# A change to a kernel

A Trainium2 kernel in raw Bass. Each change is traced through the code before it is run; then its result is given, and at the end why.

## The inputs

From the reference program:

~~~python
D_MODEL = 1024
BATCH = 1
SEQ = 256
DEPTH = 1
N_BRANCH = 4
BRANCH_W = D_MODEL // 4
POOL_WINDOWS = (2, 4, 8, 16)
POOL_GROUPS = len(POOL_WINDOWS)
POOL_GW = BRANCH_W // POOL_GROUPS
SG_HEADS = 4
SG_CHUNK = 128
SG_HD = BRANCH_W // SG_HEADS
CONV_WIDTH = 31
ATT_HEADS = 4
ATT_HD = BRANCH_W // ATT_HEADS
ATT_BLOCK = 128
COL_SIZES = (
    BRANCH_W,
    2 * BRANCH_W,
    2 * BRANCH_W,
    BRANCH_W,
    BRANCH_W,
    BRANCH_W,
    ATT_HEADS,
    N_BRANCH * D_MODEL,
)
COL_TOTAL = int(sum(COL_SIZES))
COL_SPLITS = tuple(int(i) for i in np.cumsum(COL_SIZES)[:-1])
N_EXPERTS = 64
TOP_K = 6
N_GROUPS = 8
TOPK_GROUPS = 4
EXPERT_FF = 256
SHARED_FF = 256
ROUTE_SCALE = 2.5
MOE_CHUNK = 128
EPS = 1e-6
N_MOD = 6
kernel_name = "hybrid_pool_sgmlp_conformer_fox_moe_adaln"
_drawn_inputs = setup_inputs
def setup_inputs(seed: int = 0) -> dict:
    key = jax.random.key(seed)
    ks = jax.random.split(key, 32)
    f32 = jnp.float32
    n = lambda i, shape: jax.random.normal(ks[i], shape, dtype=f32)
    L, D, E = DEPTH, D_MODEL, N_EXPERTS
    return {
        "x": n(0, (BATCH, SEQ, D)),
        "c": n(1, (BATCH, D)),
        "w_in": n(2, (L, D, COL_TOTAL)) * D ** -0.5,
        "b_f": 3.0 + 0.5 * n(3, (L, ATT_HEADS)),
        "pool_w": n(4, (L, POOL_GROUPS, POOL_GW, POOL_GW)) * POOL_GW ** -0.5,
        "pool_scale": 1.0 + 0.1 * n(5, (L, BRANCH_W)),
        "sg_ln_g": 1.0 + 0.1 * n(6, (L, BRANCH_W)),
        "sg_ln_b": 0.02 * n(7, (L, BRANCH_W)),
        "sg_w": n(8, (L, SG_HEADS, SG_CHUNK, SG_CHUNK)) * (0.5 * SG_CHUNK ** -0.5),
        "sg_b": 1.0 + 0.1 * n(9, (L, SG_HEADS, SG_CHUNK)),
        "conv_w": n(10, (L, CONV_WIDTH, BRANCH_W)) * CONV_WIDTH ** -0.5,
        "conv_b": 0.02 * n(11, (L, BRANCH_W)),
        "conv_ln_g": 1.0 + 0.1 * n(12, (L, BRANCH_W)),
        "conv_ln_b": 0.02 * n(13, (L, BRANCH_W)),
        "w_branch": n(14, (L, N_BRANCH, BRANCH_W, D)) * BRANCH_W ** -0.5,
        "w_out": n(15, (L, D, D)) * D ** -0.5,
        "mix_norm_g": 1.0 + 0.1 * n(16, (L, D)),
        "ffn_norm_g": 1.0 + 0.1 * n(17, (L, D)),
        "ada_w": n(18, (L, D, N_MOD * D)) * (0.5 * D ** -0.5),
        "ada_b": 0.02 * n(19, (L, N_MOD * D)),
        "router_w": n(20, (L, D, E)) * D ** -0.5,
        "router_bias": 0.01 * n(21, (L, E)),
        "exp_w1": n(22, (L, E, D, EXPERT_FF)) * D ** -0.5,
        "exp_w3": n(23, (L, E, D, EXPERT_FF)) * D ** -0.5,
        "exp_w2": n(24, (L, E, EXPERT_FF, D)) * EXPERT_FF ** -0.5,
        "shared_w1": n(25, (L, D, SHARED_FF)) * D ** -0.5,
        "shared_w3": n(26, (L, D, SHARED_FF)) * D ** -0.5,
        "shared_w2": n(27, (L, SHARED_FF, D)) * SHARED_FF ** -0.5,
        "final_norm_g": 1.0 + 0.1 * n(28, (D,)),
    }
def setup_inputs(seed=0):
    import zlib
    import numpy as np
    out = dict(_drawn_inputs(seed))
    spreads = {}
    factors = {'sg_ln_g': 3.095, 'sg_ln_b': 26.535, 'conv_b': 3.527, 'conv_ln_b': 3.761}
    for name, (base, spread) in spreads.items():
        noise = np.random.default_rng([zlib.crc32(name.encode()), seed]).standard_normal(out[name].shape)
        drawn = base * np.exp(spread * noise) if base else spread * noise
        out[name] = __import__('jax').numpy.asarray(drawn.astype(out[name].dtype))
    for name, factor in factors.items():
        out[name] = (out[name] * factor).astype(out[name].dtype)
    return out
~~~

## The kernel

This version passes the check below. Parts that the changes do not touch are left out, as marked.

~~~python
from contextlib import ExitStack
import concourse.bass as bass
from concourse import mybir
F32 = mybir.dt.float32
I32 = mybir.dt.int32
F32R = mybir.dt.float32r
ALU = mybir.AluOpType
ACT = mybir.ActivationFunctionType
AX = mybir.AxisListType.X
P = 128
D = 1024
T = 256
# ... lines 13 to 67 left out
CONST = {"ident": 128, "upper": 128, "strict": 128, "ones": 256,
# ... lines 69 to 86 left out
def decoder_layer(nc, a, out):
    with ExitStack() as ctx:
        def sb(name, shape, dt=F32):
            return ctx.enter_context(nc.sbuf_tensor(name, shape, dt))
# ... lines 91 to 107 left out
        ring = sb("ring", [P, SLOTS, UNIT])
        const_misc = sb("const_misc", [P, C_W + M_W])
        const, misc = const_misc[:, 0:C_W], const_misc[:, C_W:C_W + M_W]
        shared_w2 = const_misc[:, C_W + M_W - UNIT:]
        x_sb = sb("x_sb", [P, TB, D])
        h2_hT = sb("h2_hT", [P, 4 * D])
        hT = h2_hT[:, 2 * D:].rearrange("p (k t) -> p k t", k=KD)
        xg = h2_hT[:, :].rearrange("p (m k s) -> p m k s", m=GROUP, k=KD)
        router = sb("router", [P, KD, E])
        r_bias = sb("r_bias", [P, E])
        part2 = sb("part2", [P, 2, 512])
        ssq = sb("ssq", [P, 8])
        rstd = sb("rstd", [P, 16])
        stats = sb("stats", [P, TB, 6])
        mv = sb("mv", [P, TB, 2])
        need = sb("need", [P, TB])
        wsum = sb("wsum", [P, TB])
        most = sb("most", [P, 3])
        over = sb("over", [P, 3])
        n_pass = sb("n_pass", [P, 1], I32)
        top8 = sb("top8", [P, TB, 8])
# ... lines 129 to 144 left out
        reg3 = sb("reg3", [P, 2 * D])
# ... lines 146 to 149 left out
        reg4 = sb("reg4", [P, 2 * D])
# ... lines 151 to 169 left out
            glu = c6(2, PAD + T)
            conv = c6(2, T)
            sq_c = c6(2, T)
            sig_c = c6(2, T)
            mean_c, rs_c = sig_c[:, 0, :], sig_c[:, 1, :]
            zp = c6(2, PP + T)
            pooled = c6(2, T)
            sig = c6(LAG + 2, 2 * T)
            gb = c6(2 * T)
            logit = sig[:, 0:2, 0:384]
            f_tiles = sig[:, 0, 0:T]
            v_sb = sig[:, 2, :].rearrange("p (b c) -> p b c", b=TB)
            par = early("par", [P, P_W])
            crep = early("crep", [P, KD, 32])
            csig = early("csig", [P, KD])
            cact = early("cact", [P, KD])
            ada_c = early("ada_c", [P, 4, 4])
            a_c = early("a_c", [P, KD])
            s_c = early("s_c", [P, KD])
            nmax = early("nmax", [P, HEADS, 2])
            psum_p = early("psum_p", [P, HEADS, 2])
            rden = early("rden", [P, HEADS, 2])
            fz = sig[0:HEADS, 3:5, :].rearrange("p a t -> p (a t)")[:, 0:3 * T].rearrange("p (r t) -> p r t", r=3)
        y_part = [sb(f"y_part{i}", [P, D], F32R) for i in range(2)]
        take = sb("take", [P, 2, GROUP, TB, 2 * CAP], F32R)
        give = sb("give", [P, 2, P], F32R)
        gate_parts = sb("gate_parts", [P, TB, 2, E], F32R)
        turner = sb("turner", [P, 2, P + 8], F32R)
        turned = const[:, C_AT["inv"]:C_AT["inv"] + 4 * P].rearrange("p (r j s) -> p r j s", r=2, j=2)
        h_part = [sb(f"h_part{i}", [P, TB, KD, P], F32R) for i in range(2)]
        hid_s = router[:, :, :].rearrange("p k e -> p (k e)").rearrange("p (t f) -> p t f", t=TB)
        sc_T = turned[:, 0, :, :]
        def gathered_at(parity, m, k):
            return xg[:, k // 2, k % 2 * GROUP + m, :] if parity else xg[:, m, k % 2 * GROUP + k // 2, :]
# ... lines 204 to 209 stand in the diff
        flat2 = part2[:, :, :].rearrange("p m n -> p (m n)")
        cr = carver(flat2, 2 * 512)
        score, sel, gt, eq = cr(TB, E), cr(TB, E), cr(TB, E), cr(TB, E)
        pre, picked, gates = cr(TB, E), cr(TB, E), cr(TB, E)
        cm = carver(gate_m, D)
        top = cm(TB, GROUPS, 8)
        gs, gt_g, eq_g, pre_g = (cm(TB, GROUPS) for _ in range(4))
        hidT_s = x_sb[:, 0, 0:4 * P].rearrange("p (b j t) -> p b j t", b=TB, j=2)
        spare_half = [gate_m, flat2]
        spare_w1 = scale_f.rearrange("p (k f) -> p k f", f=FF)
        ch = carver(shift_f, D)
        sg1, th, hid = ch(FF), ch(FF), ch(FF)
# ... lines 222 to 228 stand in the diff
        B_SCORE = [0, 1]
        B_SHARED = [7, 4]
        landed = [sem(f"landed{s}") for s in range(SLOTS)]
        w13_landed = [sem(f"w13_landed{r}") for r in range(RING_PAIRS)]
        w13_low = [sem(f"w13_low{r}") for r in range(RING_PAIRS)]
        w13_half = sem("w13_half")
        spare_landed = sem("spare_landed")
        w2_landed = [sem(f"w2_landed{r}") for r in range(RING_PAIRS)]
        w13_used = [sem(f"w13_used{r}") for r in range(RING_PAIRS)]
        w2_used = [sem(f"w2_used{r}") for r in range(RING_PAIRS)]
        names = """x_in const_in par_in misc_in late_in bias_in v_step a_step p_step
            final_in c_sig c_rep x_sq x_var x_rstd xn_done xT_done ada_done ada_read col_done acc_step ac_done h_done
            unit_done g_top f_half f_tiled f_done f_read exp_f cum_done cum_rows  conv_done
            q_done k_done tv_done sigv_done v_var v_rstd vn_done tu_done sigu_done
            sgw_done sg_done sg_y pooled_done pool_mm pool_y zero_done
            csum_done conv_c cvar_done conv_var conv_rstd conv_n conv_sig conv_y
            logits_done logit_done exp_done prob_done pT_done pT_read av_done av_y
            gb_done merged_done branch_done acc_done cast_done cast_read out_mm
            x2_done x2_sq x2_var x2_rstd h2_done h2T_done h2T_read
            part_done rest_done sc_half sc_read sc_mm score_done picked_done rank_done npass_done sh_done sh_sig sh_hid sh_T sh_TT sw2_in
            take_built pair_gates gate_mm slot_gated gathered gath_read first_read sig1_done th_done hid_done turn_done turn_read
            sw2_gated x2_top give_read y0_done y_gated y_top y_low y_high pos_next sum_done x3_sq x3_var x3_rstd last_scaled last_done fin_done stored""".split()
        S = {n: sem(n) for n in names}
        unit_read = [sem(f"unit_read{b}") for b in range(2)]
        def cn(name, lo=0, hi=None):
            at = C_AT[name]
            return const[:, at + lo:at + (CONST[name] if hi is None else hi)]
        def pr(name, lo=0, hi=None):
            at = P_AT[name]
            return par[:, at + lo:at + (PARAM[name] if hi is None else hi)]
        ident = cn("ident")
        def unit(u):
            return ring[:, SLOT[u], :]
        def linker(eng, s):
# ... lines 263 to 281 left out
        def used_up(u):
            kind, i = u
            return {"ada": (S["ada_done"], i + 1) if i < N_EARLY else (S["acc_done"], i - N_EARLY + 1), "mix": (S["unit_done"], i + 1), "gate": (S["unit_done"], 9 + i),
# ... lines 285 to 290 left out
        def _(sp):
            sp.dma_start(x_sb[:, :, :], a["x"][0].rearrange("(b p) d -> p b d", p=P)).then_inc(S["x_in"], 16)
            for u in UNITS:
# ... lines 294 to 296 left out
                dst = unit(u)
                if len(src.shape) == 3:
                    dst = dst.rearrange("p (k n) -> p k n", k=src.shape[1])
                sp.dma_start(dst, src).then_inc(landed[SLOT[u]], 16)
            def load_13(r, e, w, it, cols=slice(0, UNIT)):
                sp.dma_start(ring[:, 6 * r + 2 * e + w, cols],
                             w13_src[w][bass.ds(it * (2 * RING_PAIRS) + (2 * r + e), 1), :, cols].rearrange("e p n -> (e p) n"))\
                  .then_inc(w13_low[r] if cols == LOW else w13_landed[r], 16)
            def load_2(r, e, it):
                sp.dma_start(ring[:, 6 * r + 4 + e, :],
                             w2_src[bass.ds(it * (2 * RING_PAIRS) + (2 * r + e), 1)].rearrange("e p n -> (e p) n"))\
# ... lines 308 to 330 left out
            for r in range(RING_PAIRS):
# ... lines 332 to 335 left out
                if r:
                    sp.wait_ge(S["acc_done"], N_GATE)
# ... lines 338 to 354 left out
            passes = sp.value_load(n_pass[0:1, 0:1], min_val=1, max_val=MAX_PASS)
            with sp.Fori(BODIES - 1, passes * BODIES) as b:
                load_body(b, b % BODIES)
            sp.wait_ge(w13_used[0], passes * STEPS)
            sp.dma_start(final_g, a["final_norm_g"].rearrange("(o d) -> o d", o=1).partition_broadcast(P)).then_inc(S["final_in"], 16)
            for k in range(4):
                sp.wait_ge(*[(S["fin_done"], k + 1), (S["last_done"], 1)][k == 3])
                tb, hf = 1 - k // 2, k % 2
                sp.dma_start(out[0, tb * P:(tb + 1) * P, hf * 512:(hf + 1) * 512],
                             h2[:, tb, hf * 512:(hf + 1) * 512]).then_inc(S["stored"], 16)
            sp.wait_ge(S["stored"], 64)
        @block.gpsimd
        def _(pool):
            link = linker(pool, S["p_step"])
            link(pool.memset(glu[:, :, 0:PAD], 0.0))
            def fill(t, value, count):
                pool.memset(t, value).then_inc(S["zero_done"], 1)
                pool.wait_ge(S["zero_done"], count)
            fill(zp[:, :, 0:PP], 0.0, 1)
            pool.wait_ge(S["ada_done"], N_EARLY)
            pool.dma_start(misc, a["misc"]).then_inc(S["misc_in"], 16)
            pool.dma_start(const[:, C_EARLY:], a["const"][:, C_EARLY:]).then_inc(S["misc_in"], 16)
            pool.dma_start(router[:, :, :], a["router_w"][0].rearrange("(p k) e -> p k e", k=KD)).then_inc(S["late_in"], 16)
            pool.dma_start(r_bias[:, :], a["router_bias"][0:1, :].partition_broadcast(P)).then_inc(S["late_in"], 16)
            fill(w2s[:, :, 0:PP], 0.0, 2)
            fill(w4s[:, :, 0:PP], 0.0, 3)
            fill(w8s[:, 0:PP], 0.0, 4)
            pool.wait_ge(S["xT_done"], 2 * KD)
            fill(qa[HD:KA, :, :], 1.0, 5)
            fill(ka[HD:KA, :, :], 1.0, 6)
            pool.wait_ge(S["sg_y"], 1)
            pool.wait_ge(S["pool_mm"], 1)
            pool.dma_start(shared_w2, a["shared_w2"][0].rearrange("(p j) d -> p (j d)", j=2)).then_inc(S["sw2_in"], 16)
            pool.wait_ge(S["pT_done"], HEADS)
            pool.wait_ge(S["av_done"], 1)
# ... lines 390 to 395 stand in the diff
        @block.scalar
        def _(act):
            link = linker(act, S["a_step"])
            act.dma_start(par[:, :], a["par"]).then_inc(S["par_in"], 16)
            act.dma_start(const[:, 0:C_EARLY], a["const"][:, 0:C_EARLY]).then_inc(S["const_in"], 16)
            act.wait_ge(S["par_in"], 16)
            act.activation(csig[:, :], pr("c"), ACT.Sigmoid).then_inc(S["c_sig"], 1)
            act.wait_ge(S["x_in"], 16)
            for tb in range(TB):
                link(act.activation(junk[:, :], x_sb[:, tb, :], ACT.Square, accum_out=ssq[:, tb:tb + 1]))
            act.activation(ssq[:, 2:4], ssq[:, 0:2], ACT.Copy, scale=1.0 / D).then_inc(S["x_sq"], 1)
            act.wait_ge(S["x_var"], 1)
            act.activation(rstd[:, 2:4], rstd[:, 0:2], ACT.Sqrt).then_inc(S["x_rstd"], 1)
            for i in range(4):
                act.wait_ge(S["ada_done"], 2 * i + 2)
                act.activation(part[:, i, :], bank[i][:, :], ACT.Copy).then_inc(S["ada_read"], 1)
                if i % 2:
                    act.wait_ge(S["xT_done"], 2 * KD)
                    act.wait_ge(S["ac_done"], i + 1)
                    for k in (2 * i, 2 * i + 1):
                        act.activation(hT[:, k, :], bank[4 + k // 2][:, (k % 2) * 256:(k % 2 + 1) * 256], ACT.Identity,
                                       bias=s_c[:, k:k + 1], scale=a_c[:, k:k + 1]).then_inc(S["h_done"], 1)
            def read_unit(i):
                act.wait_ge(S["unit_done"], i + 1)
            def ub(i):
                return bank[B_UNIT[i % 2]]
            read_unit(0)
            act.activation(sig_c[:, 0, :], bank[B_UNIT_0[0]][:, 0:T], ACT.Sigmoid).then_inc(S["g_top"], 1)
            act.activation(sig_c[:, 1, :], bank[B_UNIT_0[1]][:, 0:T], ACT.Sigmoid).then_inc(unit_read[0], 1)
            read_unit(2)
            act.wait_ge(S["f_half"], 1)
            act.activation(f_tiles[:, :], bank[7][:, 0:T], ACT.Copy).then_inc(S["f_tiled"], 1)
            act.wait_ge(S["zero_done"], 6)
            for h in range(HEADS):
# ... lines 430 to 582 left out
        def _(dve):
# ... lines 584 to 611 left out
            for h in range(HEADS):
                dve.tensor_tensor(sgw[:, h, :], sgw[:, h, :], cn("upper"), ALU.mult).then_inc(S["sgw_done"], 1)
# ... lines 614 to 628 left out
            dve.tensor_tensor_scan(fz[:, 0, :], const[0:HEADS, C_AT["ones"]:C_AT["ones"] + T], fz[:, 2, :], 0.0,
# ... lines 630 to 645 left out
            def accumulate(i):
# ... lines 647 to 649 left out
                acc = part2[:, m % 2, :]
                dve.wait_ge(landed[SLOT[u]], 16 * (FILLS[u] + 1))
                if half == 0 and m >= 2:
                    dve.wait_ge(S["cast_done"], m - 1)
# ... lines 654 to 662 left out
                dve.sem_inc(S["acc_done"], 1)
            conv_taps(0, CONV_FIRST)
            def mask_and_max(h):
# ... lines 666 to 668 left out
                dve.tensor_tensor(logit[:, h % 2, :], bank[4 + h][:, 0:384], cn("mask"), ALU.add)\
# ... lines 670 to 711 left out
            inv = cn("inv").rearrange("p (j t) -> p j t", j=2)
# ... lines 713 to 725 left out
            link(dve.tensor_tensor(zu[:, :, :], zu[:, :, :], tu[:, :, :], ALU.mult))
            conv_taps(CONV_FIRST + 4, TAPS)
            dve.wait_ge(S["sg_done"], 1)
            link(dve.tensor_tensor(tu[:, :, :], bank[5][:, :].rearrange("p (j t) -> p j t", j=2), sg_bias[:, :, :], ALU.add))
            dve.tensor_tensor(y[:, 1, :, :], tu[:, :, :], zu[:, :, :], ALU.mult).then_inc(S["sg_y"], 1)
            dve.wait_ge(S["pool_mm"], 1)
            for j in range(2):
                dve.tensor_scalar(y[:, 0, j, :], bank[6][:, j * T:(j + 1) * T], pr("pool_scale", j, j + 1), None, ALU.mult)\
                   .then_inc(S["pool_y"], 1)
            def conv_norm_1():
                dve.wait_ge(S["csum_done"], 1)
                link(dve.tensor_scalar(mean_c[:, :], bank[7][:, 0:T], 1.0 / BW, None, ALU.mult))
                for j in range(2):
                    link(dve.tensor_tensor(conv[:, j, :], conv[:, j, :], mean_c[:, :], ALU.subtract))
                dve.tensor_tensor(sq_c[:, :, :], conv[:, :, :], conv[:, :, :], ALU.mult).then_inc(S["conv_c"], 1)
            def conv_norm_2():
                dve.wait_ge(S["cvar_done"], 1)
                link(dve.tensor_scalar(rs_c[:, :], bank[6][:, 0:T], 1.0 / BW, EPS, ALU.mult, ALU.add))
                dve.reciprocal(rs_c[:, :], rs_c[:, :]).then_inc(S["conv_var"], 1)
            def merge(g):
                dc, n = g // 4, g % 4
                dve.wait_ge(unit_read[g % 2], g // 2 + 5)
                dve.wait_ge(S["branch_done"], g + 1)
                dst = merged[:, 2 * dc:2 * dc + 2, :].rearrange("p k t -> p (k t)")
                o = dst if n == 0 else gb[:, :]
                if n and 3 * dc + n > 1:
                    dve.wait_ge(S["merged_done"], 3 * dc + n - 1)
                dve.tensor_tensor(o, bank[4 + g % 2][:, :], sig[:, g % (LAG + 2), :], ALU.mult).then_inc(S["gb_done"], 1)
                if n:
                    dve.wait_ge(S["gb_done"], g + 1)
                    dve.tensor_tensor(dst, dst, gb[:, :], ALU.add).then_inc(S["merged_done"], 1)
            def cast_out(m):
                cols = slice((m % 2) * 512, (m % 2 + 1) * 512)
                dst = [gate_m, scale_b, shift_f, gate_f][m // 2][:, cols]
# ... lines 760 to 766 stand in the diff
                                                   op0=ALU.add, op1=ALU.mult)
                ins.then_inc(S["cast_read"], 1)
            conv_norm_1()
            accumulate(0)
            conv_norm_2()
            accumulate(1)
            dve.wait_ge(S["conv_rstd"], 1)
            for j in range(2):
                link(dve.tensor_tensor(conv[:, j, :], conv[:, j, :], mean_c[:, :], ALU.mult))
                dve.tensor_scalar(conv[:, j, :], conv[:, j, :], pr("conv_g", j, j + 1), pr("conv_beta", j, j + 1),
                                  ALU.mult, ALU.add).then_inc(S["conv_n"], 1)
            dve.wait_ge(S["conv_sig"], 1)
            dve.tensor_tensor(y[:, 2, :, :], conv[:, :, :], sq_c[:, :, :], ALU.mult).then_inc(S["conv_y"], 1)
            for g in range(N_GATE):
                merge(g)
                if g % 2 and g >= 3:
                    cast_out((g - 3) // 2)
                if g + AHEAD < N_GATE - 2:
                    accumulate(g + AHEAD)
            accumulate(N_GATE - 2)
            accumulate(N_GATE - 1)
            def residual_2(k):
                tb, cols = k // 2, slice((k % 2) * 512, (k % 2 + 1) * 512)
                dve.wait_ge(S["out_mm"], k + 1)
                if k == 0:
                    dve.wait_ge(S["cast_read"], 6)
                if k:
                    dve.wait_ge(S["x2_done"], k)
                link(dve.tensor_tensor(gb[:, :], bank[OUT_BANK[k]][:, :], gate_m[:, cols], ALU.mult))
                dve.tensor_tensor(x_sb[:, tb, cols], x_sb[:, tb, cols], gb[:, :], ALU.add).then_inc(S["x2_done"], 1)
                dve.wait_ge(S["x2_done"], k + 1)
                link(dve.tensor_tensor(h2[:, tb, cols], x_sb[:, tb, cols], scale_f[:, cols], ALU.mult))
            def norm_2(tb):
                dve.wait_ge(S["x2_sq"], 2 * tb + 2)
# ... lines 801 to 817 left out
            def pick(tb, vals, n, k, m_gt, m_eq, m_pre):
# ... lines 819 to 824 left out
                link(dve.tensor_tensor_scan(m_pre, cn("ones", 0, n), m_eq, 0.0, ALU.mult, ALU.add))
# ... lines 826 to 840 left out
                pick(tb, sel[:, tb, :], E, TOPK, picked[:, tb, :], eq[:, tb, :], pre[:, tb, :]).then_inc(S["picked_done"], 1)
            iota = cn("iota").unsqueeze(1).to_broadcast([P, 2, CAP])
            iota_2 = cn("iota").unsqueeze(1).unsqueeze(1).to_broadcast([P, TB, 2, CAP])
            def place(tb):
                dve.wait_ge(S["rank_done"], tb + 1)
                ranks = bank[B_SCORE[tb]][:, 256:256 + 2 * E]
                link(dve.scalar_tensor_tensor(out=pos[:, tb, :], in0=ranks[:, 0:E], scalar=1.0, in1=picked[:, tb, :],
                                              op0=ALU.add, op1=ALU.mult))
                link(dve.tensor_scalar(pos[:, tb, :], pos[:, tb, :], -1.0, None, ALU.add))
                for m in range(GROUP):
                    pp = pos[:, tb, 2 * m:2 * m + 2].unsqueeze(2).to_broadcast([P, 2, CAP])
                    dve.tensor_tensor(take[:, 0, m, tb, :].rearrange("p (e s) -> p e s", e=2), iota, pp, ALU.is_equal)\
                       .then_inc(S["take_built"], 1)
                link(dve.tensor_reduce(most[:, tb:tb + 1], ranks[:, E:2 * E], AX, ALU.max))
            def passes_needed():
                link(dve.tensor_reduce(most[:, 2:3], most[:, 0:2], AX, ALU.max))
                link(dve.tensor_tensor(over[:, :], most[:, 2:3].to_broadcast([P, 3]), cn("thr"), ALU.is_gt))
                link(dve.tensor_reduce(most[:, 2:3], over[:, :], AX, ALU.add))
                dve.tensor_scalar(n_pass[:, :], most[:, 2:3], 1.0, None, ALU.add).then_inc(S["npass_done"], 1)
            def build(m, first, before):
                sl = slice(first, first + 2) if isinstance(first, int) else bass.ds(first, 2)
                if not isinstance(first, int):
                    dve.wait_ge(S["pos_next"], before)
                pp = pos[:, :, sl].unsqueeze(3).to_broadcast([P, TB, 2, CAP])
                dve.tensor_tensor(take[:, m // GROUP, m % GROUP, :, :].rearrange("p t (e s) -> p t e s", e=2), iota_2, pp,
                                  ALU.is_equal).then_inc(S["take_built"], 2)
                dve.wait_ge(S["take_built"], before * 2 + 2)
                dve.tensor_scalar(pos[:, :, sl], pos[:, :, sl], -float(CAP), None, ALU.add).then_inc(S["pos_next"], 1)
            def pair_gates(r, first):
                sl = slice(first, first + 2) if isinstance(first, int) else bass.ds(first, 2)
                dve.tensor_copy(turner[:, r, P:P + 8].rearrange("p (t i e) -> p t i e", t=TB, i=2), gate_parts[:, :, :, sl])\
                   .then_inc(S["pair_gates"], 1)
            def shared_product(tb):
                dve.wait_ge(S["sh_sig"], tb + 1)
                link(dve.tensor_tensor(hid_s[:, tb, :], hid_s[:, tb, :], bank[B_SHARED[tb]][:, 0:FF], ALU.mult))
# ... lines 876 to 881 stand in the diff
            place(1)
            trailing(1)
            passes_needed()
            for k in (1, 3):
                dve.wait_ge(S["gathered"], k + 1)
                dve.tensor_copy(gathered_row(0, k), bank[B_FIRST[1]][:, :].rearrange("p (m s) -> p m s", m=GROUP))\
                   .then_inc(S["first_read"], 1)
            shared_product(0)
            dve.wait_ge(S["take_built"], 2 * GROUP)
            dve.tensor_scalar(pos[:, :, 0:2 * GROUP], pos[:, :, 0:2 * GROUP], -float(CAP), None, ALU.add)\
               .then_inc(S["pos_next"], GROUP)
            for m in range(GROUP, BODY_PAIRS):
                build(m, 2 * m, m)
            link(dve.tensor_tensor(gt[:, :, :], score[:, :, :], picked[:, :, :], ALU.mult))
            link(dve.tensor_reduce(wsum[:, :], gt[:, :, :], AX, ALU.add))
            link(dve.reciprocal(wsum[:, :], wsum[:, :]))
            link(dve.tensor_scalar(wsum[:, :], wsum[:, :], ROUTE_SCALE, None, ALU.mult))
            link(dve.tensor_tensor(gates[:, :, 0:E], gt[:, :, :], wsum[:, :].unsqueeze(2).to_broadcast([P, TB, E]), ALU.mult))
            link(dve.tensor_copy(gate_parts[:, :, 0, :], gates[:, :, :]))
            link(dve.tensor_tensor(gate_parts[:, :, 1, :], gates[:, :, :], gate_parts[:, :, 0, :], ALU.subtract))
            for r in range(2):
                link(dve.tensor_copy(turner[:, r, 0:P], ident))
                pair_gates(r, 2 * r)
            shared_product(1)
            cast_out(7)
            def body(use):
                for m in range(BODY_PAIRS):
                    n = use * BODY_PAIRS + m
                    r = m % 2
                    dve.wait_ge(S["gate_mm"], n + 1)
                    for tb in range(TB):
                        for e in range(2):
                            q, at = slice(CAP * (2 * tb + e), CAP * (2 * tb + e + 1)), P + 4 * tb + e
                            dve.tensor_reduce(slot_gate[q, r:r + 1], bank[B_Y[0]][q, at:at + 3:2], AX, ALU.add)\
                               .then_inc(S["slot_gated"], 1)
# ... lines 917 to 940 left out
            dve.wait_ge(S["cast_read"], 8)
# ... lines 942 to 970 left out
        def _(pe):
            def mm(o, lhsT, rhs, start=True, stop=True):
                return pe.matmul(o, lhsT, rhs, start=start, stop=stop, skip_group_check=True)
# ... lines 974 to 976 left out
            def ada(i):
# ... lines 978 to 980 left out
                for q in range(4):
                    ins = mm(bank[i // 2][32 * q:32 * q + 32, :], crep[:, 4 * (i % 2) + q, :], w[:, q, :], i % 2 == 0, i % 2 == 1)
# ... lines 983 to 988 left out
            def keep_busy(count):
                pe.wait_ge(S["ac_done"], 1)
                for i in range(count):
                    mm(bank[0][:, 256:512], ident, x_sb[:, 0, 0:256])
# ... lines 993 to 1018 left out
            def forget_sum():
                pe.wait_ge(S["f_tiled"], 1)
                mm(bank[7][0:HEADS, T:2 * T], cn("fold_f"), f_tiles[:, :]).then_inc(S["f_done"], 1)
            def channels(i, u, between=None):
                b, w = begin_unit(i, u)
                for m in range(2):
                    if m and between:
                        between()
                    for k in range(KD):
                        ins = mm(b[:, m * T:(m + 1) * T], w[:, k, m * P:(m + 1) * P], hT[:, k, :], k == 0, k == KD - 1)
                ins.then_inc(S["unit_done"], 1)
            def tokens(i, u):
                b, w = begin_unit(i, u)
                for tb in range(TB):
                    for k in range(KD):
                        ins = mm(b[:, tb * BW:(tb + 1) * BW], hT[:, k, tb * P:(tb + 1) * P], w[:, k, :], k == 0, k == KD - 1)
                ins.then_inc(S["unit_done"], 1)
            def logits(h):
                b = bank[4 + h]
                mm(b[:, 0:P], qa[:, h, 0:P], ka[:, h, 0:P])
                mm(b[:, P:P + T], qa[:, h, P:T], ka[:, h, :]).then_inc(S["logits_done"], 1)
# ... lines 1040 to 1046 left out
            for half in range(2):
                if half:
                    pe.wait_ge(S["h_done"], KD)
                for m in range(2):
                    for k in range(half * (KD // 2), (half + 1) * (KD // 2)):
                        ins = mm(bank[B_UNIT_0[m]][:, 0:T], w[:, k, m * P:(m + 1) * P], hT[:, k, :], k == 0, k == KD - 1)
# ... lines 1053 to 1056 left out
            for k in range(KD):
                ins = mm(bank[7][32 * (k % 4):32 * (k % 4) + 32, 0:T], wf[:, k, :], hT[:, k, :], k < 4, k >= 4)
# ... lines 1059 to 1063 left out
            pe.wait_ge(S["cum_rows"], 32)
            for h in range(HEADS):
                logits(h)
            tokens(5, ("mix", 5))
            channels(6, ("mix", 6))
            turn_probs(0)
            turn_probs(1)
            channels(7, ("mix", 7))
            turn_probs(2)
            turn_probs(3)
            def attend():
                pe.wait_ge(unit_read[0], 3)
                for h in range(HEADS):
                    pe.wait_ge(S["pT_read"], HEADS if h == 0 else h + 1)
                    lo, c = 64 * (h % 2), (h // 2) * T
                    vh = slice(h * HD, (h + 1) * HD)
                    mm(bank[4][lo:lo + HD, c:c + P], v_sb[:, 0, vh], probT[:, h, 0:P])
                    mm(bank[4][lo:lo + HD, c + P:c + T], v_sb[:, 0, vh], probT[:, h, P:T], True, False)
                    ins = mm(bank[4][lo:lo + HD, c + P:c + T], v_sb[:, 1, vh], probT[:, h, T:T + P], False, True)
                ins.then_inc(S["av_done"], 1)
            def spatial():
                pe.wait_ge(S["vn_done"], TB)
                pe.wait_ge(S["sgw_done"], HEADS)
                for h in range(HEADS):
                    lo, c = 64 * (h % 2), (h // 2) * T
                    for tb in range(TB):
                        ins = mm(bank[5][lo:lo + HD, c + tb * P:c + (tb + 1) * P], zv[:, tb, h * HD:(h + 1) * HD],
                                 sgw[:, h, :])
                ins.then_inc(S["sg_done"], 1)
            def pool_linear():
                pe.wait_ge(S["pooled_done"], 1)
                for j in range(2):
                    ins = mm(bank[6][:, j * T:(j + 1) * T], pool_w[:, j, :], pooled[:, j, :])
                ins.then_inc(S["pool_mm"], 1)
            def channel_sum(b, src, done):
# ... lines 1099 to 1109 stand in the diff
                if n == 0:
                    ready(("branch", dc))
                if g < 4:
                    pe.wait_ge(*[(S["pool_y"], 2), (S["sg_y"], 1), (S["conv_y"], 1), (S["av_y"], 1)][n])
                if g == 0:
                    pe.wait_ge(S["av_y"], 1)
                if g >= 2:
                    pe.wait_ge(S["gb_done"], g - 1)
                w = unit(("branch", dc)).rearrange("p (n j d) -> p n j d", n=NB, j=2)
                for m in range(2):
                    for j in range(2):
                        ins = mm(b[:, m * T:(m + 1) * T], w[:, n, j, m * P:(m + 1) * P], y[:, n, j, :], j == 0, j == 1)
                ins.then_inc(S["branch_done"], 1)
            for g in range(N_GATE):
                channels(8 + g, ("gate", g))
                if g == 0:
                    attend()
                if g == 1:
                    spatial()
                    pool_linear()
                if g == CONV_AT - 1:
                    pe.wait_ge(S["conv_done"], 2 * TAPS)
                    channel_sum(bank[7], conv, S["csum_done"])
                if g == CONV_AT:
# ... lines 1134 to 1146 stand in the diff
                    for k in range(4):
                        ins = pe.transpose(bank[OUT_BANK[2 * tb + q]][:, k * P:(k + 1) * P],
                                           h2[:, tb, 4 * q + k::KD], ident)
                    ins.then_inc(S["h2T_done"], 1)
            for i in range(4):
                ready(("out", i))
            for k in range(4):
                tb, hf = k // 2, k % 2
                if k == 0:
                    pe.wait_ge(S["conv_var"], 1)
                    pe.wait_ge(S["conv_c"], 1)
                if k == 2:
                    pe.wait_ge(S["gb_done"], N_GATE)
                if k == 3:
                    turn_h2(0)
                for j in range(KD):
                    pe.wait_ge(S["merged_done"], 3 * (j // 2 + 1))
                    w = unit(("out", j // 2))
# ... lines 1165 to 1171 stand in the diff
                    pe.wait_ge(S["late_in"], 32)
                for k in range(0, KD, 2):
                    for c in range(2):
                        ins = mm(bank[B_SCORE[tb]][E * c:E * c + E, 0:P], router[:, k + c, :], hT[:, k + c, tb * P:(tb + 1) * P],
                                 k == 0, k == KD - 2)
                ins.then_inc(S["sc_half"], 1)
            def route_sum(tb):
                pe.wait_ge(S["sc_read"], tb + 1)
                mm(bank[B_SCORE[tb]][:, P:P + E], sc_T[:, tb, 0:P], cn("fold")).then_inc(S["sc_mm"], 1)
            for u in (("sw1", 0), ("sw3", 0)):
                ready(u)
            lo = SLOT[("sw1", 0)]
            sw13 = ring[:, lo:lo + 2, :].rearrange("p w (k f) -> p w k f", k=KD)
            def shared_hidden(tb, first, last):
                for k in range(first, last):
                    ins = mm(bank[B_SHARED[tb]][:, :].rearrange("p (w f) -> p w f", w=2), hT[:, k, tb * P:(tb + 1) * P],
                             sw13[:, :, k, :], k == 0, k == KD - 1)
                if last == KD:
                    ins.then_inc(S["sh_done"], 1)
            def rank(tb):
                pe.wait_ge(S["picked_done"], tb + 1)
                mm(bank[B_SCORE[tb]][:, 256:256 + E], cn("strict"), picked[:, tb, :])
                mm(bank[B_SCORE[tb]][:, 256 + E:256 + 2 * E], cn("ones", 0, P), picked[:, tb, :]).then_inc(S["rank_done"], 1)
            def gather(group, k, to=B_GATH):
                for tb in range(TB):
                    rows = bank[to][:, :].rearrange("p (m t s) -> p m t s", m=GROUP, t=TB)[:, :, tb, :]
                    for i in range(2):
                        ins = mm(rows, h_part[i][:, tb, k, :], take[:, group, :, tb, :], i == 0, i == 1)
                ins.then_inc(S["gathered"], 1)
            route_half(0)
            shared_hidden(0, 0, 1)
            route_sum(0)
            shared_hidden(0, 1, 2)
            turn_h2(1)
# ... lines 1206 to 1226 left out
            def scatter(b, hf, start=False, stop=False):
                for i in range(2):
                    for tb in range(TB):
                        side = slice(2 * CAP * tb, 2 * CAP * (tb + 1))
                        ins = mm(bank[B_OUT[2 * tb + hf]][:, :], give[side, b, :], y_part[i][side, hf * 512:(hf + 1) * 512],
                                 start and i == 0, stop and i == 1)
                return ins
            def pair_turned(before, n, r, parity, gm):
# ... lines 1235 to 1237 left out
                mm(bank[B_Y[0]][:, 0:P + 8], take[:, parity, gm, :, :], turner[:, r, :]).then_inc(S["gate_mm"], 1)
            def body(use):
                for m in range(BODY_PAIRS):
                    n = use * BODY_PAIRS + m
                    first = isinstance(use, int) and n == 0
                    opening = isinstance(use, int) and n == 1
                    r, gm, parity = m % 2, m % GROUP, m // GROUP
                    step = use * (BODY_PAIRS // 2) + m // 2
                    if not first:
                        pe.wait_ge(S["gath_read"], 2 * n + FIRST_READS)
                    spared = isinstance(use, int) and n == SPARE_PAIR
                    halves = m == BODY_PAIRS - 1 or isinstance(use, int) and n == 2
                    late = r == SPARE_PAIR % 2 and not (isinstance(use, int) and n < SPARE_PAIR)
                    if spared:
                        pe.wait_ge(spare_landed, 80)
                    w13 = ring[:, 6 * r:6 * r + 4, :].rearrange("p (e w) (k f) -> p e w k f", e=2, k=KD)
                    for k in range(KD):
                        if k == 0 and halves:
                            pe.wait_ge(w13_low[r], use * 64 + 32 if m == SPARE_PAIR else 64)
                        if k == (KD - 1 if first else KD // 2):
                            pair_turned(not first, n, r, parity, gm)
                        if k == (KD // 2 if halves else 0):
                            pe.wait_ge(w13_landed[r], step * 64 + (16 if late else 64))
                        if first and k == KD // 2:
                            for kk in range(KD // 2, KD):
                                first_gather(kk)
                        if first:
                            pe.wait_ge(S[first_reader[k][0]], first_reader[k][1])
                        for q in range(4):
                            side = slice(CAP * q, CAP * (q + 1))
                            if spared and q % 2 and k >= KD // 2:
                                for half, w_k in ((slice(0, FF), spare_w1[:, k - KD // 2, :]), (slice(FF, 2 * FF), w13[:, 1, 1, k, :])):
                                    ins = mm(bank[B_HID][side, half], gathered_at(parity, gm, k)[:, side], w_k, False, k == KD - 1)
                                continue
                            w_k = spare_w[:, :, k, :] if spared and q % 2 == 0 else w13[:, q % 2, :, k, :]
                            ins = mm(bank[B_HID][side, :].rearrange("p (w f) -> p w f", w=2),
                                     gathered_at(parity, gm, k)[:, side], w_k, k == 0, k == KD - 1)
                        if first and k == KD // 2 - 1:
                            ins.then_inc(w13_half, 1)
                    ins.then_inc(w13_used[r], 1)
                    if gm == 0:
                        pe.wait_ge(S["take_built"], 2 * n + 4 * GROUP)
# ... lines 1280 to 1287 stand in the diff
                        scatter(1 - r, 1, opening)
                    pe.wait_ge(S["hid_done"], n + 1)
                    for j in range(2):
                        ins = pe.transpose(bank[B_HID][:, j * P:(j + 1) * P], hid[:, j::2], ident)
                    ins.then_inc(S["turn_done"], 1)
                    pe.wait_ge(S["gath_read"], 2 * n + (FIRST_READS + 1))
                    gather(1 - parity, 2 * gm + 1)
                    pe.wait_ge(S["turn_read"], n + 1)
                    pe.wait_ge(S["give_read"], n + 1)
                    pe.wait_ge(w2_landed[r], step * 32 + (16 if late else 32))
                    for hf in range(2):
                        for j in range(2):
                            for q in range(4):
                                side = slice(CAP * q, CAP * (q + 1))
                                w2 = spare_half[j] if spared and q % 2 == 0 else ring[:, 6 * r + 4 + q % 2, j * D:(j + 1) * D]
                                ins = mm(bank[B_Y[hf]][side, :], turned[:, r, j, side], w2[:, hf * 512:(hf + 1) * 512], j == 0, j == 1)
                        ins.then_inc(w2_used[r] if hf else S["y0_done"], 1)
            spare_w = spare[:, :, :].rearrange("p w (k f) -> p w k f", k=KD)
            for use in range(SPLIT):
                body(use)
            pe.wait_ge(S["gath_read"], 2 * BODY_PAIRS * SPLIT + FIRST_READS)
            for tb in range(TB):
                for j in range(2):
                    ins = pe.transpose(bank[B_GATH][:, (2 * tb + j) * P:(2 * tb + j + 1) * P], hid_s[:, tb, j::2], ident)
            ins.then_inc(S["sh_T"], 1)
            for k in range(4):
                tb, hf = k // 2, k % 2
                ins = mm(bank[B_OUT[k]][:, :], ident, x_sb[:, tb, hf * 512:(hf + 1) * 512], False, False)
                if k == 0:
                    ins.then_inc(S["x2_top"], 1)
            pe.wait_ge(S["sw2_gated"], 2)
            pe.wait_ge(S["sh_TT"], 1)
            for k in range(4):
                tb, hf = k // 2, k % 2
                for j in range(2):
                    mm(bank[B_OUT[k]][:, :], hidT_s[:, tb, j, :],
# ... lines 1324 to 1334 left out
def constants():
# ... lines 1336 to 1341 left out
    c["ones"][:] = 1
# ... lines 1343 to 1393 left out
~~~

## The check

Each version is built for the chip and then run in the instruction-level simulator with its race detector on. The run must end, and the outputs must be finite and agree with the reference within bounds. A version can fail by a data race, a semaphore race, a deadlock, NaN or inf, wrong values, a read of memory that it has not written, or a refusal by the build. The simulator fills memory that was never written with NaN and refuses most reads of bytes that still belong to an earlier tile.

## Change 1, to the kernel above

~~~diff
--- before.py
+++ after.py
@@ -204,6 +204,7 @@
         def gathered_row(parity, k):
             return xg[:, k // 2, k % 2 * GROUP:(k % 2 + 1) * GROUP, :] if parity else xg[:, :, k % 2 * GROUP + k // 2, :]
         slot_gate = sb("slot_gate", [P, 2])
+        cond = sb("cond", [P, 512])
         spare = sb("spare", [P, 2, UNIT])
         pos = const[:, C_AT["upper"]:C_AT["upper"] + P].rearrange("p (b e) -> p b e", b=TB)
         gb2 = part2[:, 0, :]
@@ -222,7 +223,6 @@
         bank = [ctx.enter_context(nc.psum_tensor(f"bank{i}", [P, 512], F32)) for i in range(8)]
         B_UNIT = [0, 1]
         B_UNIT_0 = [0, 4]
-        B_CAST = [3, 3, 3, 3, 3, 3, 3, 2]
         B_OUT = [0, 1, 2, 3]
         B_GATH, B_HID, B_Y = 4, 5, [6, 7]
         B_FIRST = [6, 3]
@@ -390,6 +390,13 @@
             for dst, v in ((gate_m, 2), (scale_b, 4), (shift_f, 3), (gate_f, 5)):
                 pool.dma_start(dst, a["ada_bp"][0:1, v * D:(v + 1) * D].partition_broadcast(P)).then_inc(S["bias_in"], 16)
             pool.dma_start(scale_f, a["ffn_norm_g"][0:1, :].partition_broadcast(P)).then_inc(S["bias_in"], 16)
+            def cast(m):
+                pool.wait_ge(S["acc_done"], 2 * m + 2)
+                if m:
+                    pool.wait_ge(S["cast_read"], m)
+                pool.partition_all_reduce(cond[:, :], part2[:, m % 2, :], P, bass.bass_isa.ReduceOp.add).then_inc(S["cast_done"], 1)
+            for m in range(8):
+                cast(m)
             pool.wait_ge(S["final_in"], 16)
             pool.wait_ge(S["last_scaled"], 1)
             pool.tensor_tensor(h2[:, 0, 512:D], h2[:, 0, 512:D], final_g[:, 512:D], ALU.mult).then_inc(S["last_done"], 1)
@@ -760,7 +767,7 @@
                 dve.wait_ge(S["cast_done"], m + 1)
                 if m == 0:
                     dve.wait_ge(S["bias_in"], 80)
-                ins = dve.tensor_tensor(dst, bank[B_CAST[m]][:, :], dst, ALU.add)
+                ins = dve.tensor_tensor(dst, cond[:, :], dst, ALU.add)
                 if m // 2 == 1:
                     link(ins)
                     ins = dve.scalar_tensor_tensor(out=scale_f[:, cols], in0=dst, scalar=1.0, in1=scale_f[:, cols],
@@ -876,6 +883,7 @@
                 dve.tensor_tensor(hid_s[:, tb, :], hid_s[:, tb, :], bank[B_SHARED[tb]][:, FF:2 * FF], ALU.mult)\
                    .then_inc(S["sh_hid"], 1)
             dve.wait_ge(S["late_in"], 32)
+            dve.wait_ge(S["cast_done"], 8)
             route(0)
             route(1)
             place(0)
@@ -1099,11 +1107,6 @@
                 for j in range(2):
                     ins = mm(b[:, 0:T], cn("ones", 0, P), src[:, j, :], j == 0, j == 1)
                 ins.then_inc(done, 1)
-            def cast(m):
-                pe.wait_ge(S["acc_done"], 2 * m + 2)
-                if m:
-                    pe.wait_ge(S["cast_read"], min(m, 6))
-                mm(bank[B_CAST[m]][:, :], cn("ones", 0, P), part2[:, m % 2, :]).then_inc(S["cast_done"], 1)
             def branch(g):
                 dc, n = g // 4, g % 4
                 b = bank[4 + g % 2]
@@ -1134,13 +1137,10 @@
                     pe.wait_ge(S["conv_c"], 1)
                     pe.wait_ge(S["pool_y"], 2)
                     channel_sum(bank[6], sq_c, S["cvar_done"])
-                if g % 2 and g >= 5:
-                    cast((g - 5) // 2)
                 if g >= LAG:
                     branch(g - LAG)
             for g in range(N_GATE - LAG, N_GATE):
                 branch(g)
-            cast(6)
             def turn_h2(tb):
                 pe.wait_ge(S["h2_done"], tb + 1)
                 for q in range(2):
@@ -1165,7 +1165,6 @@
                     ins = mm(bank[OUT_BANK[k]][:, :], merged[:, j, tb * P:(tb + 1) * P],
                              w[:, (j % 2) * D + hf * 512:(j % 2) * D + (hf + 1) * 512], j == 0, j == KD - 1)
                 ins.then_inc(S["out_mm"], 1)
-            cast(7)
             def route_half(tb):
                 pe.wait_ge(S["h2T_read"], 2 * tb + 2)
                 if tb == 0:
@@ -1280,8 +1279,6 @@
                     if first:
                         pe.wait_ge(S["sh_hid"], TB)
                     gather(1 - parity, 2 * gm)
-                    if opening:
-                        pe.wait_ge(S["cast_read"], 8)
                     if not first:
                         scatter(1 - r, 0, opening)
                         pe.wait_ge(S["y_high"], n)
~~~

### Trace

1. Hunks in order.
 - Hunk 1 adds `cond = sb("cond", [P, 512])`, F32, 2048 bytes per partition, between `slot_gate` and `spare`.
 - Hunk 2 drops `B_CAST` (banks 3 and 2).
 - Hunk 3 adds `cast(m)` for m = 0..7 on GpSimd. It reads `part2[:, m % 2, :]`, writes `cond`, waits on `acc_done` and `cast_read`, and increments `cast_done`.
 - Hunk 4 makes `cast_out` read `cond` instead of a bank.
 - Hunk 5 adds a VectorE wait for `cast_done` 8 before `route(0)`.
 - Hunks 6, 7 and 8 remove the TensorE `cast` definition and its calls.
 - Hunk 9 removes the TensorE wait `cast_read` 8 before the opening scatter.

2. Is the new sum the same quantity? The old matmul with `cn("ones", 0, P)` gave every partition the sum over 128 partitions. `partition_all_reduce(cond, part2[...], P, ...ReduceOp.add)` names the same sum on [128, 512]. Input and output are both SBUF, so the rule that GpSimd cannot touch PSUM is met. The Trainium skill does not give this call's argument rules, so a small build risk stays.

3. Can the counts deadlock? `accumulate(0)` and `accumulate(1)` precede the loop, and the first looped call is `accumulate(0 + AHEAD)`, so AHEAD is 2 if every index is visited.
 - m = 0: GpSimd waits `acc_done` 2, giving `cast_done` 1. At g = 2, `accumulate(4)` waits `cast_done` 1, and nothing in `cast(0)` needs a later VectorE action.
 - At g = 3, `cast_out(0)` gives `cast_read` 1. `cast(1)` waits `acc_done` 4 and `cast_read` 1. At g = 4, `accumulate(6)` waits `cast_done` 2, which is reachable.
 - Middle: at g = 8, `accumulate(10)` has m = 5 and waits `cast_done` 4. `cast(3)` needs `cast_read` 3, supplied by `cast_out(2)` at g = 7.
 - Last: `cast_out(6)` at g = 15 needs `acc_done` 14, and `accumulate(13)` ran at g = 11. `accumulate(14)` waits `cast_done` 6, whose `cast(5)` needs `cast_read` 5, already posted. `cast(7)` needs `acc_done` 16 and `cast_read` 7, both posted before the new wait for 8. No cycle appears.

4. Does GpSimd reach the casts? Among its waits before them are `sg_y` 1, `pool_mm` 1 and `av_done` 1, the last posted by `attend()` at TensorE g = 0. VectorE first waits on `cast_done` at g = 2, or g = 3 for `cast_out(0)`, while its earlier work for attention does not need a cast. The bias DMAs are issued before the casts, so `bias_in` 80 is also reachable.

5. Is `cond` itself, one buffer now, guarded? `cast(m)` waits `cast_read` m, meaning `cast_out(m-1)` has read it, and `cast_out(m)` waits `cast_done` m + 1. For m = 4 these are 4 and 5. For m // 2 == 1 the increment moves to the second instruction, after the read. The reuse is ordered in both directions, and each count has one possible source.

6. Can `part2` be overwritten under a cast? `accumulate(2m)` waits `cast_done` m - 1, so the cast two blocks back has finished reading. `score` and its neighbours are carved from `flat2`; the new `cast_done` 8 stands before `route(0)`. That closes the last read, `cast(7)`'s.

7. What did the removed TensorE waits protect? The `cast_read` 8 wait before the opening scatter protected bank 2 from `cast_out(7)`, which no longer reads a bank. It also ordered all earlier VectorE reads. Those reads precede `shared_product(1)`, whose `sh_hid` reaches 2, and TensorE still has `pe.wait_ge(S["sh_hid"], TB)` when `first`. Thus the rank and first-gather reads of banks 0, 1 and 3 stay ordered. The other removed cast waits guarded banks 2 and 3 and `part2`, all handled above.

8. Does `gate_f` need the removed wait? Its VectorE side keeps `dve.wait_ge(S["cast_read"], 8)`. Printed TensorE spare weights use `spare`, `gate_m`, `flat2`, `scale_f` and the ring, so none reads `gate_f`.

9. Whose bytes are `cond`'s? The lines `glu = c6(...)` to `fz = ...` are indented one level deeper than `y_part = ...`, and several use `early(...)`. That is the shape of an inner scope closing before `y_part`. Tensors allocated afterwards can reuse the bytes of the early ones. This suits `y_part`, `take`, `h_part` and `spare`, which hold late data. Is it suitable for `cond`? Its first write is `cast(0)`, possible once `acc_done` is 2 and attention is done, and casts run beside VectorE's merges and after them.

10. Where would it fall from the scope's base? CAP is 32 and GROUP 4. The bytes before it are 8192 (`y_part`) + 4096 (`take`) + 1024 (`give`) + 1024 (`gate_parts`) + 1088 (`turner`) + 16384 (`h_part`) + 8 = 31816. `cond` spans about 31816 to 33864. On the early side, `glu` 572, `conv`, `sq_c`, `sig_c` and `pooled` 512 each, `zp` 544, `sig` at least 5 * 512 and `gb` 512 floats make 6236 floats or 24944 bytes, assuming PAD 30 and PP 16. `par`, `crep` and the small tensors follow. Further early buffers may stand in the left-out lines, with `y` and `merged` still live during the merges.

11. What would overlap mean? ScalarE sigmoids into `sig`, VectorE merges and TensorE reads of `y` or `merged` would share bytes with GpSimd's write. The waits of `cast(m)` name only `acc_done` and `cast_read`; none names gate sigmoids, branches or output matmuls. At m = 0 the write can happen while VectorE merges gates 0 to 2. Nothing printed orders all such accesses. The early footprint and the backing of `c6` are left out, so overlap is likely but not proven.

12. Space: growth is 2 KiB and the total cannot be formed from printed lines. The heavy overlaying hints at a full SBUF, so a refusal remains possible.

13. Weighing: the semaphore protocol, counts, `part2` reuse and removed bank waits hold. The exposed place is the allocation of `cond` among late tensors while it is written in the early phase. The forecast is a data race on aliased SBUF bytes, with refusal for space second. A pass needs the early scope to end below byte 31816 or not to free its memory.

Verdict before the run: it fails with a data race (chance of passing: 42 in 100).

### Result

The version passed the check. It also gave the right result on a Trainium2 chip.

## Why change 1 passed

A near version failed with a data race:

~~~text
RaceCondition: Single-core race (core 0)
WRITE(part2) without proper synchronization with prior op READ(part2) which is Pool instruction #30, but this WRITE is only synchronized with Pool instructions through #29.
Prior Instruction I-706 :  PL PartitionAllReduce wait:S[cast_read]>=7 out=[dt.float32@cond_set:[[512, 128], [1, 512]]] in=[dt.float32@part2_set+512:[[1024, 128], [1, 512]]] isa_opcode=240 verify=True op_name=PartitionAllReduce _channels=128 _reduce_op=ReduceOp.add  update:S[cast_done]++1
[cut]
~~~

From that version to this one:

~~~diff
--- before.py
+++ after.py
@@ -884,4 +884,5 @@
                    .then_inc(S["sh_hid"], 1)
             dve.wait_ge(S["late_in"], 32)
+            dve.wait_ge(S["cast_done"], 8)
             route(0)
             route(1)
~~~

The easiest break is the last reduction, `cast(7)`, which reads `part2[:, 1, :]` on GpSimd while VectorE moves on to routing. `flat2` is a view of `part2`. If TB is 2 and E 64, `score` to `eq` fill its first 512 floats, and `pre` and `picked` start the second half. `cast_out(7)`, which waits for `cast_done` 8, comes only after `shared_product(1)`, far behind `route(0)`. `cast_out(6)` gave VectorE only `cast_done` 7.

The added `dve.wait_ge(S["cast_done"], 8)` before `route(0)` closes this. The near version lacked it. Its message names the PartitionAllReduce with `wait:S[cast_read]>=7` and input `part2_set+512`, which is `cast(7)`, and a write ordered only through Pool instruction #29. The writer is not printed; likely it is in `pick`, whose `m_gt` is bound to `picked` and whose `m_pre` is bound to `pre`, both in the second half. In the original kernel `cast(7)` stood on TensorE ahead of `route_half(0)`, so later TensorE increments likely covered it.

The rule, that a read on one engine needs a semaphore before another engine overwrites the bytes, comes from the message and the skill's account of unsynchronised engines. The wait cannot deadlock: `cast(7)` needs `acc_done` 16 and `cast_read` 7, both posted earlier. `cond` is held by `cast_read` m and `cast_done` m + 1.

The trace in hindsight. The forecast was wrong. Steps 9 to 11 went wrong: "overlap is likely but not proven" treated an indentation level as evidence of a live alias under `cond`. The trace's own numbers did not show an overlap. It placed `cond` at 31816 and the carved early buffers at 24944 bytes or more, since `sig` was counted with only 5 rows. The printed small tensors from `crep` to `rden` add 328 floats, or 1312 bytes (KD 8, HEADS 4), giving 26256. That leaves about 5560 bytes for `par` and any unseen buffers before an overlap exists, and their sizes are not printed. The offset from the scope's base was itself assumed. The printed lines therefore supported an open question, not a likely race. Both the simulator and the chip run show no harm from `cond`'s placement.

Step 6 found the decisive wait and closed it correctly, but the last step let the unproved alias outweigh it. Step 13 also set too strict a condition for a pass: an overlap with bytes whose last use is already ordered before the casts would be harmless. Step 12's possible refusal for space is not present in the passing version. The semaphore counts in steps 3 to 7 recount correctly.

To carry over. When a read of a shared scratch buffer moves to another engine, find the next writer through every view of that buffer and check that its engine waits for the last moved read, not the one before it. Weigh a suspected alias by the bytes and by whether their last use is already ordered before the new write, not by scope indentation alone.
